# A change to a kernel

A Trainium2 kernel in raw Bass. Each change is traced through the code before it is run; then its result is given, and at the end why.

## The inputs

From the reference program:

~~~python
D_MODEL = 1024
BATCH = 1
SEQ = 512
DEPTH = 2
GRID_W = 64
CTX_LEN = 256
Q_BLOCK = 128
EPS = 1e-6
ROPE_BASE = 10000.0
H_A = 8
Q_LORA = 384
KV_LORA = 256
NOPE_A = 64
ROPE_A = 32
V_A = 64
H_B = 4
DH_B = 64
V_B = 2 * DH_B
D_FF = 2816
CONV_W = 3
QKV_B = H_B * 2 * DH_B
IN_W = Q_LORA + KV_LORA + ROPE_A + 3 * QKV_B + 2 * D_MODEL
N_EVEN = (DEPTH + 1) // 2
N_ODD = DEPTH // 2
POOL_WINDOWS = (2, 4, 8, 16)
POOL_GROUPS = 4
POOL_WIDTH = D_MODEL // 2
POOL_GDIM = POOL_WIDTH // POOL_GROUPS
SGU_GROUPS = 4
SGU_WIDTH = D_MODEL // 2
SGU_GDIM = SGU_WIDTH // SGU_GROUPS
SGU_CHUNK = 128
EVEN_IN = POOL_WIDTH + 2 * SGU_WIDTH
EVEN_MIX = POOL_WIDTH + SGU_WIDTH
NSA_HEADS = 8
NSA_KV_GROUPS = 2
NSA_HPG = NSA_HEADS // NSA_KV_GROUPS
NSA_HEAD_DIM = 64
NSA_WIDTH = NSA_HEADS * NSA_HEAD_DIM
NSA_KV_WIDTH = NSA_KV_GROUPS * NSA_HEAD_DIM
CMP_BLOCK = 32
CMP_STRIDE = 16
CMP_HIDDEN = 128
SEL_BLOCK = 64
SEL_TOPK = 16
WINDOW = 512
FORCE_SCORE = 1.0e4
ROPE_THETA = 500000.0
def setup_inputs(seed=0):
    out = dict(first_inputs(seed))
    for name, value in second_inputs(seed + 1).items():
        if name != "x":
            out[name + "_2"] = value
    return out
def setup_inputs(seed=0):
    import zlib
    import numpy as np
    out = dict(_drawn_inputs(seed))
    spreads = {}
    factors = {'g_mix': 8.0,
     'g_ffn': 3.745,
     'g_q': 8.0,
     'g_kv': 8.0,
     'lam_q1': 7.201,
     'lam_k1': 8.0,
     'lam_q2': 6.692,
     'lam_k2': 7.873,
     'g_sub': 8.0,
     'conv_b': 8.0,
     'ev_sgu_ln_b_2': 6.504,
     'od_cmp_k_pos_2': 8.0}
    for name, (base, spread) in spreads.items():
        noise = np.random.default_rng([zlib.crc32(name.encode()), seed]).standard_normal(out[name].shape)
        drawn = base * np.exp(spread * noise) if base else spread * noise
        out[name] = __import__('jax').numpy.asarray(drawn.astype(out[name].dtype))
    for name, factor in factors.items():
        out[name] = (out[name] * factor).astype(out[name].dtype)
    return out
~~~

## The kernel

This version passes the check below. Parts that the changes do not touch are left out, as marked.

~~~python
import math
from contextlib import ExitStack
import concourse.bass as bass
import numpy as np
from concourse import mybir
P = 128
D = 1024
DC = D // P
N_LAT, N_CTX = 512, 256
N_TOK = N_LAT + N_CTX
CTX, LAT = (0, N_CTX), (N_CTX, N_TOK)
DEPTH = 2
GRID_W = 64
EPS = 1e-6
H_A, NOPE_A, ROPE_A, V_A = 8, 64, 32, 64
Q_LORA, KV_LORA = 384, 256
H_B, DH_B = 4, 64
F = 2816
FC = F // P
QKV_B = H_B * 2 * DH_B
Z_CQ, Z_CKV, Z_KR = 0, Q_LORA, Q_LORA + KV_LORA
Z_DQ = Z_KR + ROPE_A
Z_DK, Z_DV = Z_DQ + QKV_B, Z_DQ + 2 * QKV_B
Z_GA = Z_DQ + 3 * QKV_B
Z_GB = Z_GA + D
POOL_WINDOWS = (2, 4, 8, 16)
GC = 4
T2 = 512
TT = T2 // P
NSA_H, NSA_G, NSA_D = 8, 2, 64
CMP_BLOCK, CMP_STRIDE = 32, 16
N_CMP = (T2 - CMP_BLOCK) // CMP_STRIDE + 1
SEL_BLOCK, SEL_TOPK, WINDOW = 64, 16, 512
NSA_ROPE, NSA_THETA = NSA_D // 4, 500000.0
RET_H, RET_D, RET_THETA = 4, 128, 10000.0
O_Q = 0
O_KC, O_VC, O_KS, O_VS, O_KW, O_VW = (512 + 128 * i for i in range(6))
O_GT = 512 + 768
O_RQ = O_GT + 3 * NSA_H
O_RK, O_RV, O_RG = O_RQ + 512, O_RQ + 1024, O_RQ + 1536
assert SEL_TOPK >= T2 // SEL_BLOCK and WINDOW >= T2
MASKED = -1.0e30
ADA_ON_PE = (0, 2, 4)
ALU = mybir.AluOpType
ACT = mybir.ActivationFunctionType
AX = mybir.AxisListType
# ... lines 47 to 49 left out
SLOT = 2048
N_SLOTS = 2
HALF_FC = FC // 2
HEAD_Q, HEAD_KV = (NOPE_A + ROPE_A) * Q_LORA // P, (NOPE_A + V_A) * KV_LORA // P
BANK = 512
def blocks_of(name):
    def step(start, end, width):
        return [[(a, min(a + width, end))] for a in range(start, end, width)]
    if name == "w_ada":
# ... lines 59 to 85 left out
ROWS = {"w_ada": D, "w_in": D, "w_uq": Q_LORA, "w_ukv": KV_LORA, "w_br": 512, "w_out": D, "w_up": D,
        "w_down": F // 2, "ffn_up": D, "ffn_down": F // 2, "ev_w_in": D, "ev_w_out": D, "od_w_in": D, "od_w_out": D,
        "cmp_w1": CMP_BLOCK * NSA_D}
LAYERS = {n: 1 if n[:3] in ("ev_", "od_") else DEPTH for n in ROWS}
LAYERS["w_down"] = LAYERS["ffn_down"] = 2 * DEPTH
def block_table(name):
    nk, at, out = ROWS[name] // P, 0, []
    for _ in range(LAYERS[name]):
        for ranges in blocks_of(name):
            w = sum(b - a for a, b in ranges)
            out.append((at, nk, w))
            at += P * nk * w
    return out, at
# ... lines 99 to 102 left out
def columns(spec):
    at, out = 0, {}
    for name, n in spec:
        out[name] = (at, at + n)
        at += n
    return out, at
# ... lines 109 to 118 left out
    def matmul(*a, **k):
        return lambda e: e.matmul(*a, **k)
    @staticmethod
    def transpose(*a, **k):
        return lambda e: e.transpose(*a, **k)
    @staticmethod
    def activation(*a, **k):
        return lambda e: e.activation(*a, **k)
    @staticmethod
    def tensor_tensor(*a, **k):
        return lambda e: e.tensor_tensor(*a, **k)
    @staticmethod
    def tensor_scalar(*a, **k):
        return lambda e: e.tensor_scalar(*a, **k)
    @staticmethod
    def scalar_tensor_tensor(*a, **k):
        return lambda e: e.scalar_tensor_tensor(*a, **k)
    @staticmethod
    def tensor_reduce(*a, **k):
        return lambda e: e.tensor_reduce(*a, **k)
    @staticmethod
    def tensor_copy(*a, **k):
        return lambda e: e.tensor_copy(*a, **k)
    @staticmethod
    def reciprocal(*a, **k):
        return lambda e: e.reciprocal(*a, **k)
    @staticmethod
    def memset(*a, **k):
        return lambda e: e.memset(*a, **k)
    @staticmethod
    def tensor_tensor_reduce(*a, **k):
        return lambda e: e.tensor_tensor_reduce(*a, **k)
    @staticmethod
    def bn_stats(*a, **k):
        return lambda e: e.bn_stats(*a, **k)
    @staticmethod
    def bn_aggr(*a, **k):
        return lambda e: e.bn_aggr(*a, **k)
    @staticmethod
    def affine_select(*a, **k):
        return lambda e: e.affine_select(*a, **k)
class Line:
    def __init__(self, sem, in_turn=False):
        self.sem, self.count, self.steps, self.seen = sem, 0, [], {}
        self.in_turn = in_turn
    def wait(self, *tickets):
        for t in tickets:
            if t is None or self.seen.get(id(t[0]), 0) >= t[1]:
                continue
            self.seen[id(t[0])] = t[1]
            self.steps.append(lambda e, t=t: e.wait_ge(t[0], t[1]))
    def do(self, step, *after):
        self.wait(*after)
        if self.in_turn:
            self.wait(self.last)
        self.count += 1
        self.steps.append(lambda e: step(e).then_inc(self.sem, 1))
        return self.sem, self.count
    def silent(self, step):
        self.steps.append(step)
    def dma(self, dst, src, loaded):
        self.steps.append(lambda e: e.dma_start(dst, src).then_inc(loaded, 16))
    @property
    def last(self):
        return (self.sem, self.count) if self.count else None
    def run(self, engine):
        for step in self.steps:
            step(engine)
class Layout:
    def __init__(self, arena, start, end):
        self.arena, self.at, self.end = arena, start, end
    def __call__(self, *shape):
        n = int(np.prod(shape))
        a = self.at
        self.at += n
        assert self.at <= self.end, (self.at, self.end)
        v = self.arena[:, a:a + n]
        if len(shape) == 2:
            return v.rearrange("p (a b) -> p a b", a=shape[0])
        if len(shape) == 3:
            return v.rearrange("p (a b c) -> p a b c", a=shape[0], b=shape[1])
        return v
def build(nc, dram, out, plan, stop=None):
    with ExitStack() as ctx:
# ... lines 203 to 205 left out
        ws = ctx.enter_context(nc.sbuf_tensor("split_weights", [P, N_SLOTS * 2 * SLOT], F32R))
        ws = ws[:, :].rearrange("p (i s n) -> p i s n", i=N_SLOTS, s=2)
        hs = ctx.enter_context(nc.sbuf_tensor("split_inputs", [P, 2 * DC * N_TOK], F32R))
        with nc.sbuf_tensor("before_hidden", [P, hid_at], F32), \
                nc.sbuf_tensor("split_hidden", [P, 2 * HALF_FC * N_TOK], F32R) as hid:
            pass
        arena = ctx.enter_context(nc.sbuf_tensor("arena", [P, arena_n], F32))
        psum = ctx.enter_context(nc.psum_tensor("psum", [P, 8 * BANK], F32))
        def sem(name):
            return ctx.enter_context(nc.semaphore(name))
# ... lines 216 to 220 left out
        def small_load(dst, src, *after):
            small = small_load.sem[small_load.n % 12]
            k = small_load.n // 12 + 1
            small_load.n += 1
            sp.wait(*after, (small, 16 * (k - 1)) if k > 1 else None)
            sp.dma(dst, src, small)
            return small, 16 * k
        small_load.sem = [sem(f"small_{i}") for i in range(12)]
        small_load.n = 0
        bank_free = {b: [] for b in range(8)}
        def take(b):
            pe.wait(*bank_free[b])
            bank_free[b] = []
            return psum[:, b * BANK:(b + 1) * BANK]
        class Ring:
            def __init__(self, banks):
                self.banks, self.n = banks, 0
            def next(self):
                b = self.banks[self.n % len(self.banks)]
                self.n += 1
                return b, take(b)
        def mm(dst, pairs, *after, each=()):
            pe.wait(*after)
            n = len(pairs)
            for i, (l, r) in enumerate(pairs):
                if each:
                    pe.wait(each[i])
                if i < n - 1:
                    pe.silent(op.matmul(dst, l, r, start=(i == 0), stop=False))
            return pe.do(op.matmul(dst, l, r, start=(n == 1), stop=True))
        def gather():
            marks = [q.last for q in (pe, act, dve, pool)]
            for q in (pe, act, dve, pool):
                q.wait(*marks)
            return marks
        def split(hi, lo, x, t, *free):
            t_hi = act.do(op.activation(hi, x, ACT.Copy), t, *free)
            t_lo = dve.do(op.tensor_tensor(lo, x, hi.bitcast(F32), ALU.subtract), t, t_hi, *free)
            return t_hi, t_lo
        def mm3(dst, pairs, *after, each=()):
            return mm(dst, [x for l, r in pairs for x in ((l[0], r[0]), (l[0], r[1]), (l[1], r[0]))], *after,
                      each=[t for t in each for _ in range(3)])
# ... lines 263 to 272 left out
            def __init__(self, name, layer, block, is_split):
                at, nk, w = tables[name][layer * per_layer[name] + block]
                assert nk * w <= SLOT
                self.slot, freed = raw_free.pop(0)
                raw_n[self.slot] += 1
                self.nk, self.w, self.is_split = nk, w, is_split
                self.raw = raw[self.slot][:, 0:nk * w]
                sp.wait(*freed)
                sp.dma(self.raw, dram[name][at:at + P * nk * w].rearrange("(p n) -> p n", p=P),
                       slot_sem[self.slot])
                self.ready = [(slot_sem[self.slot], 16 * raw_n[self.slot])]
            def prepare(self):
                if not self.is_split:
                    self.v = self.raw.rearrange("p (k w) -> p k w", k=self.nk)
                    return
                self.place, freed = split_free.pop(0)
                hi, lo = (ws[:, self.place, s, 0:self.nk * self.w] for s in range(2))
                self.ready = split(hi, lo, self.raw, self.ready[0], *freed)
                raw_free.append((self.slot, self.ready))
                self.hi, self.lo = (x.rearrange("p (k w) -> p k w", k=self.nk) for x in (hi, lo))
            def part(self, k, a, b):
                if not self.is_split:
                    return self.v[:, k, a:b]
                return self.hi[:, k, a:b], self.lo[:, k, a:b]
            def free(self, ticket):
                if self.is_split:
                    split_free.append((self.place, [ticket]))
                else:
                    raw_free.append((self.slot, [ticket]))
        planned = [0]
        def run_ahead():
            while raw_free and plan is not None and planned[0] < len(plan):
                loads.append(Block(*plan[planned[0]]))
                planned[0] += 1
            while loads and len(prepared) < 2 and (split_free or not loads[0].is_split):
                b = loads.pop(0)
                b.prepare()
                prepared.append(b)
                while raw_free and plan is not None and planned[0] < len(plan):
                    loads.append(Block(*plan[planned[0]]))
                    planned[0] += 1
        def Weights(name, layer, block, is_split=True):
            used.append((name, layer, block, is_split))
            if plan is None:
                b = Block(*used[-1])
                b.prepare()
                return b
            assert plan[len(used) - 1] == used[-1]
            if not prepared:
                run_ahead()
            b = prepared.pop(0)
            run_ahead()
            return b
# ... lines 326 to 331 left out
        t_ident = small_load(ident, dram["ident"])
        t_ones = pool.do(op.memset(ones, 1.0))
        eps_col = common(1)
        t_eps = pool.do(op.memset(eps_col, EPS))
        for q in (pe, act, dve, pool):
            q.wait(t_ident, t_eps)
        wide = common(2, D)
        row_all = common(2 * T2)
        row = row_all.rearrange("p (a b) -> p a b", a=2)
        rstd = common(2, T2)
        vec2 = common(DEPTH, NV2)
        vecx = common(NV2X)
        vec = common(DEPTH, NV1)
        common_end = common.at
        row_n, row_free, row_owner = [0], [[], []], [None, None]
        def next_row():
            i = row_n[0] % 2
            row_n[0] += 1
            if row_owner[i]:
                row_owner[i].flush()
            return i, row[:, i, :]
        rstd_free = [[], []]
        def rsqrt(out, total, n, *after, eps=None):
            eps = eps_col if eps is None else eps
            t = act.do(op.activation(out, total, ACT.Ln, bias=eps, scale=1.0 / n), *after)
            return act.do(op.activation(out, out, ACT.Exp, scale=-0.5), t)
        class Squares:
            def __init__(self, n, width, which=0):
                self.n, self.width, self.which, self.c, self.pending = n, width, which, 0, []
                self.bank, self.ps = 6 + which, None
            def add(self, view, *after):
                i, s = next_row()
                s = s[:, 0:view.shape[1]]
                t = act.do(op.activation(s, view, ACT.Square), *after, *row_free[i])
                self.pending.append((i, s, t))
                row_owner[i] = self
            def flush(self):
                for i, s, t in self.pending:
                    if self.ps is None:
                        self.ps = take(self.bank)[:, 0:s.shape[1]]
                    pe.wait(t)
                    self.t = pe.do(op.matmul(self.ps, ones, s, start=(self.c == 0), stop=(self.c == self.n - 1)))
                    self.c += 1
                    row_free[i] = [self.t]
                    row_owner[i] = None
                self.pending = []
            def finish(self):
                self.flush()
                assert self.c == self.n
                r = rstd[:, self.which, 0:self.ps.shape[1]]
                t = rsqrt(r, self.ps, self.width, self.t, *rstd_free[self.which])
                bank_free[self.bank].append(t)
                return r, t
        def norm(src, n, width, ranges, emit, *after):
            done = {}
            for k, (a, b) in enumerate(ranges):
                sq = Squares(n, width, k)
                for c in range(n):
                    sq.add(src[:, c, a:b], *after)
                    sq.flush()
                done |= apply_norm(sq, n, a, b, emit)
            return done
        def apply_norm(sq, n, a, b, emit):
            r, t = sq.finish()
            done = {(c, a): emit(c, a, b, r, t) for c in range(n)}
            rstd_free[sq.which] = [dve.last, pool.last]
            return done
        lay = Layout(arena, common_end, arena_n)
        X = lay(DC, N_TOK)
        HS = hs[:, :].rearrange("p (s c t) -> p s c t", s=2, c=DC)
        HIDS = hid[:, :].rearrange("p (s c t) -> p s c t", s=2, c=HALF_FC)
        def h_part(k, a, b):
            return HS[:, 0, k, a:b], HS[:, 1, k, a:b]
        h_ready = {}
        def h_each(a):
            start = max(x for _, x in h_ready if x <= a)
            return [h_ready[c, start] for c in range(DC)]
        def hid_part(k, a, b):
            return HIDS[:, 0, k, a:b], HIDS[:, 1, k, a:b]
        const = lay(NK1)
        mods = [lay(6 * DC, 2) for _ in range(2)]
        gain = lay(2, DC, 2)
        lam_s = lay(DEPTH, 5)
        gsub_s = lay(DEPTH)
        region = lay.at
        def kc(name):
            a, b = K1[name]
            return const[:, a:b]
        def vc(name, j=0):
            return vec[:, layer, C1[name][0] + j:C1[name][0] + j + 1]
        all_banks = Ring(list(range(6)))
        t_silu = act.do(op.activation(silu_c, silu_c, ACT.Silu), t_c)
        scratch = Layout(arena, region, arena_n)
        first_w, t_first_w = [scratch(SLOT) for _ in range(8)], []
        for blk in range(8):
            at, nk, w = tables["w_ada"][blk]
            t_first_w.append(small_load(first_w[blk], dram["w_ada"][at:at + P * nk * w].rearrange("(p n) -> p n", p=P)))
            if blk == 0:
                t_wide = small_load(wide, dram["c_wide"])
            if blk == 5:
                x_src = dram["x_t"].rearrange("(c p) t -> p c t", p=P)
                t_x = {(c, a): small_load(X[:, c:c + 4, a:b], x_src[:, c:c + 4, a:b])
                       for a, b in (LAT, CTX) for c in (0, 4)}
        t_wide = act.do(op.activation(wide, wide, ACT.Silu), t_wide)
        def ada_pe(layer, blk):
            w = first_w[blk].rearrange("p (k n) -> p k n", k=DC)
            b, ps = all_banks.next()
            for j in range(2):
                t = mm(ps[:, 2 * j:2 * j + 2],
                       [(w[:, k, j * P:(j + 1) * P], silu_c[:, k, :]) for k in range(DC)], t_first_w[blk], t_silu)
            t = act.do(op.activation(
                mods[layer][:, 2 * blk:2 * blk + 2, :], ps[:, 0:4].rearrange("p (a b) -> p a b", b=2), ACT.Copy), t)
            bank_free[b].append(t)
            return t
        def ada_dot(layer, c, s, wt, *ready):
            t = dve.do(op.tensor_tensor_reduce(row_all, wt, wide[:, s, :], 1.0, 0.0, ALU.mult, ALU.add,
                                               mods[layer][:, c, s:s + 1]), *ready, t_wide,
                       *row_free[0], *row_free[1])
            row_free[0] = row_free[1] = [t]
            return t
        def ada_block(layer, blk, streams):
            w = Weights("w_ada", layer, blk, False)
            wt = w.raw.rearrange("p (j k) -> p j k", j=2)
            for j in range(2):
                t_dot = None
                if streams == 2 or j == 0:
                    t_dot = ada_dot(layer, 2 * blk + j, 0, wt[:, j, :], *w.ready)
                    yield
                if streams == 2 or j == 1:
                    s = streams - 1
                    t = pool.do(op.tensor_tensor(wt[:, j, :], wt[:, j, :], wide[:, s, :], ALU.mult), *w.ready,
                                t_wide, t_dot)
                    yield
                    t = act.do(op.activation(wt[:, j, :], wt[:, j, :], ACT.Copy,
                                             accum_out=mods[layer][:, 2 * blk + j, s:s + 1]), t)
            w.free(t)
            ada_ticket[layer] = [t, dve.last]
        def mods_done(layer, groups, streams, *after):
            m = mods[layer]
            for g in groups:
                for s in range(streams):
                    v = m[:, g * DC:(g + 1) * DC, s]
                    a = C1["b_ada"][0] + g * DC
                    t = dve.do(op.tensor_tensor(v, v, vec[:, layer, a:a + DC], ALU.add), *after)
            return t
        def mod(layer, g, c, s):
            return mods[layer][:, g * DC + c, s:s + 1]
        def make_gain(which, layer, g, gname, streams, t):
            a = C1[gname][0]
            for s in range(streams):
                t = dve.do(op.scalar_tensor_tensor(
                    out=gain[:, which, :, s], in0=mods[layer][:, g * DC:(g + 1) * DC, s], scalar=1.0,
                    in1=vec[:, layer, a:a + DC], op0=ALU.add, op1=ALU.mult), t)
            return t
        def modulate(layer, which, shift_group, t_mod):
            def emit(c, a, b, r, t):
                s = 0 if (a, b) == LAT else 1
                i, y = next_row()
                y = y[:, 0:b - a]
                t = dve.do(op.scalar_tensor_tensor(
                    out=y, in0=X[:, c, a:b], scalar=gain[:, which, c, s:s + 1], in1=r,
                    op0=ALU.mult, op1=ALU.mult), t, *row_free[i], t_mod)
                shift = mod(layer, shift_group, c, s)
                hi, lo = h_part(c, a, b)
                t_hi = act.do(op.activation(hi, y, ACT.Identity, bias=shift), t)
                t_lo = dve.do(op.scalar_tensor_tensor(out=lo, in0=y, scalar=shift, in1=hi.bitcast(F32),
                                                      op0=ALU.add, op1=ALU.subtract), t_hi)
                row_free[i] = [t_lo]
                return t_lo
            return emit
        t_vec = small_load(vec, dram["vec1"].rearrange("l p n -> p l n"))
        lam_q, lam_k, lam_p = scratch(2, 2, 64), scratch(2, 2, 64), scratch(2, 2, 64)
        t_l1 = small_load(lam_q, dram["lam"][:, 0].rearrange("l p a n -> p l a n"))
        t_l2 = small_load(lam_k, dram["lam"][:, 1].rearrange("l p a n -> p l a n"))
        ada_ticket = {}
        for blk in range(8):
            if blk in ADA_ON_PE:
                t = ada_pe(0, blk)
                continue
            for j in range(2):
                for s in range(2):
                    t2 = ada_dot(0, 2 * blk + j, s, first_w[blk][:, j * D:(j + 1) * D], t_first_w[blk])
        first = [t, t2]
        squares = {}
        for k, (a, b) in enumerate((LAT, CTX)):
            squares[a] = Squares(DC, D, k)
            for c in range(DC):
                squares[a].add(X[:, c, a:b], t_x[c // 4 * 4, a])
                squares[a].flush()
        t_const = small_load(const, dram["const1"])
        t_v2 = small_load(vec2, dram["vec2"].rearrange("l p n -> p l n"))
        t_vx = small_load(vecx, dram["vec2x"])
        for q in (pe, act, dve, pool):
            q.wait(t_vec, t_const, t_v2, t_vx)
        t = dve.do(op.tensor_tensor(lam_p, lam_q, lam_k, ALU.mult), t_l1, t_l2)
        t = dve.do(op.tensor_reduce(lam_s[:, :, 0:2], lam_p, AX.X, ALU.add), t)
        t = act.do(op.activation(lam_s[:, :, 2:4], lam_s[:, :, 0:2], ACT.Exp), t)
        lam_inits = [0.8 - 0.6 * math.exp(-0.3 * l) for l in range(DEPTH)]
        for l, lam_init in enumerate(lam_inits):
            t_lam = dve.do(op.scalar_tensor_tensor(
                out=lam_s[:, l, 4:5], in0=lam_s[:, l, 3:4], scalar=-lam_init, in1=lam_s[:, l, 2:3], op0=ALU.add,
                op1=ALU.subtract), t)
        for layer in range(DEPTH):
            last = layer == DEPTH - 1
            both = [LAT, CTX]
            mine = [LAT] if last else both
            lam_init = lam_inits[layer]
            t_gs = dve.do(op.tensor_scalar(gsub_s[:, layer:layer + 1], vc("g_sub"), 1.0 - lam_init, None, ALU.mult))
            t = mods_done(layer, [0, 1], 2, *first)
            t_mod = make_gain(0, layer, 1, "g_mix", 2, t)
            if plan is not None and not prepared:
                run_ahead()
            for a, b in both:
                h_ready |= apply_norm(squares[a], DC, a, b, modulate(layer, 0, 0, t_mod))
            lay = Layout(arena, region, arena_n)
            CQ, CKV = lay(Q_LORA // P, N_TOK), lay(KV_LORA // P, N_TOK)
            KR = lay(N_TOK)
            QH, KH = lay(2, N_TOK), lay(2, N_TOK)
            VH = [lay(6, P) for _ in range(2)]
            PR = lay(4, N_TOK)
            PT = lay(2, N_TOK)
            OA = lay(4, N_TOK)
            OB = arena[:, region:region + 4 * N_TOK].rearrange("p (c t) -> p c t", c=4)
            assert Q_LORA + KV_LORA >= 4 * P
            rope_tmp = lay(2, N_LAT)
            head_w = [lay(HEAD_Q + HEAD_KV) for _ in range(2)]
            def in_place(view, gname):
                def emit(c, a, b, r, t):
                    return dve.do(op.scalar_tensor_tensor(
                        out=view[:, c, a:b], in0=view[:, c, a:b], scalar=vc(gname, c), in1=r,
                        op0=ALU.mult, op1=ALU.mult), t)
                return emit
            compressed = []
            for parts, dst, ranges, gname in ((((0, 0, 2), (1, 2, 1)), CQ, mine, "g_q"), (((2, 0, 2),), CKV, both, "g_kv")):
                n = dst.shape[1]
                sqs = {a: Squares(n, n * P, k) for k, (a, b) in enumerate(ranges)}
                for blk, m0, mn in parts:
                    w = Weights("w_in", layer, blk)
                    for m in range(mn):
                        for a, b in ranges:
                            bank, ps = all_banks.next()
                            t = mm3(ps[:, 0:b - a], [(w.part(k, m * P, (m + 1) * P), h_part(k, a, b)) for k in range(DC)],
                                    *w.ready, each=h_each(a))
                            sqs[a].flush()
                            t = act.do(op.activation(dst[:, m0 + m, a:b], ps[:, 0:b - a], ACT.Copy), t)
                            bank_free[bank].append(t)
                            sqs[a].add(dst[:, m0 + m, a:b], t)
                    w.free(pe.last)
                for a, b in ranges:
                    compressed += apply_norm(sqs[a], n, a, b, in_place(dst, gname)).values()
            kr = slice(NOPE_A, NOPE_A + ROPE_A)
            w = Weights("w_in", layer, 3)
            for a, b in both:
                bank, ps = all_banks.next()
                t = mm3(ps[0:kr.stop, 0:b - a], [(w.part(k, 0, kr.stop), h_part(k, a, b)) for k in range(DC)], *w.ready,
                        each=h_each(a))
                t = act.do(op.activation(KR[kr, a:b], ps[kr, 0:b - a], ACT.Copy), t)
                bank_free[bank].append(t)
            w.free(pe.last)
            rope_n = [0]
            rope_free = [None, None]
            t_kr_ctx = act.last
            def rope(view, rows, rot, cos, sin, ring, t_in):
                i = rope_n[0] % 2
                rope_n[0] += 1
                bank, ps = ring.next()
                tmp = rope_tmp[rows, i, :]
                t = mm(ps[rows, :], [(rot[rows, 0:rows.stop - rows.start], view)], t_in)
                t2 = dve.do(op.tensor_tensor(tmp, ps[rows, :], sin[rows, :], ALU.mult), t, rope_free[i])
                bank_free[bank].append(t2)
                t = dve.do(op.tensor_tensor(view, view, cos[rows, :], ALU.mult), t)
                t = dve.do(op.tensor_tensor(view, view, tmp, ALU.add), t, t2)
                rope_free[i] = t
                return t
            t_kr = rope(KR[kr, N_CTX:N_TOK], kr, kc("rot_a"), kc("cos_a"), kc("sin_a"), all_banks, act.last)
            pe.wait(t_kr, *compressed)
            gen = Ring([4, 5, 7])
            O_BANK = 6
            head_ready, v_ready = {}, {}
            buf_free = [[], []]
            heads = [("A", h) for h in range(H_A)] + [("B", h) for h in range(H_B)]
            def ada_jobs():
                for blk in range(8, 24):
                    yield from ada_block(layer, blk, len(mine))
                if not last:
                    for blk in range(8):
                        yield from ada_block(layer + 1, blk, 2)
            ada_steps = ada_jobs()
            ob_norm, ob_ready, oa_ready = [], [], []
            def norm_ob():
                while ob_norm:
# ... lines 623 to 631 left out
                    t = dve.do(op.scalar_tensor_tensor(out=ob, in0=ob, scalar=gsub_s[:, layer:layer + 1], in1=s,
                                                       op0=ALU.mult, op1=ALU.mult), t, t_gs)
                    row_free[i] = [t]
                    ob_ready.append(t)
            head_w_loaded = {}
            def load_head_w(h, *after):
                head_w_loaded[h] = []
                for name, a, n_ in (("w_uq", 0, HEAD_Q), ("w_ukv", HEAD_Q, HEAD_KV)):
                    at, _, _ = tables[name][layer * H_A + h]
                    head_w_loaded[h].append(small_load(head_w[h % 2][:, a:a + n_], dram[name][at:at + P * n_].rearrange(
                        "(p n) -> p n", p=P), *after))
            for h in range(2):
                load_head_w(h, act.last, dve.last, pe.last)
            def pieces(n):
# ... lines 646 to 650 left out
                def project(dst, m, a, b, product, pairs, *w_ready):
                    bank, ps = gen.next()
                    t = product(ps[0:m, 0:b - a], pairs, *w_ready)
                    t = act.do(op.activation(dst[0:m, a:b], ps[0:m, 0:b - a], ACT.Copy), t, *buf_free[i])
                    bank_free[bank].append(t)
                    return t
                def proj_a():
                    d = NOPE_A + ROPE_A
                    both_w, loaded = head_w[i], head_w_loaded[h]
                    w_q = both_w[:, 0:HEAD_Q].rearrange("p (k n) -> p k n", k=Q_LORA // P)
                    w_kv = both_w[:, HEAD_Q:HEAD_Q + HEAD_KV].rearrange("p (k n) -> p k n", k=KV_LORA // P)
                    for a, b in mine:
                        t = project(q, d, a, b, mm, [(w_q[:, kk, :], CQ[:, kk, a:b]) for kk in range(3)], *loaded)
                        if (a, b) == LAT:
                            tr = t
                        ready.append(t)
                        yield
                    for a, b in both:
                        ready.append(project(k, NOPE_A, a, b, mm,
                                             [(w_kv[:, kk, 0:NOPE_A], CKV[:, kk, a:b]) for kk in range(2)]))
                    if h < 2:
                        ready.append(pool.do(op.tensor_copy(k[kr, :], KR[kr, :]), t_kr, t_kr_ctx, *buf_free[i]))
                    yield
                    ready.append(rope(q[kr, N_CTX:N_TOK], kr, kc("rot_a"), kc("cos_a"), kc("sin_a"), gen, tr))
                    bank, ps = gen.next()
                    for t6 in range(6):
                        t = mm(ps[:, t6 * V_A:(t6 + 1) * V_A],
                               [(CKV[:, kk, t6 * P:(t6 + 1) * P], w_kv[:, kk, NOPE_A:]) for kk in range(2)])
                    if h + 2 < H_A:
                        load_head_w(h + 2, t)
                    t = dve.do(op.tensor_copy(
                        v[:, :, 0:V_A], ps[:, 0:6 * V_A].rearrange("p (t e) -> p t e", t=6)), t, *buf_free[i])
                    bank_free[bank].append(t)
                    v_ready[n] = [t]
                    yield
                def proj_b():
                    w = Weights("w_in", layer, 4 + 2 * h)
                    for a, b in mine:
                        t = project(q, P, a, b, mm3, [(w.part(kk, 0, P), h_part(kk, a, b)) for kk in range(DC)], *w.ready)
                        ready.append(t)
# ... lines 691 to 699 left out
                    w.free(pe.last)
                    ready.append(rope(q[:, N_CTX:N_TOK], slice(0, P), kc("rot_b"), kc("cos_b"), kc("sin_b"), gen, tq))
                    ready.append(rope(k[:, N_CTX:N_TOK], slice(0, P), kc("rot_b"), kc("cos_b"), kc("sin_b"), gen, tk))
                    yield
                    w = Weights("w_in", layer, 5 + 2 * h)
# ... lines 705 to 721 left out
            def next_stat():
                i = stat_n[0] % n_stat
                stat_n[0] += 1
                return i, stats[:, i, :]
            def softmax_rows(s_ps, n, scale, p_dst, p_free, t_scores, s_bank, accum, accum_free):
                si, st = next_stat()
                t = dve.do(op.tensor_reduce(st[:, 0:1], s_ps[:, 0:n], AX.X, ALU.max), t_scores, stat_free[si])
                t = dve.do(op.tensor_scalar(st[:, 1:2], st[:, 0:1], -scale, None, ALU.mult), t)
                t = act.do(op.activation(p_dst[:, 0:n], s_ps[:, 0:n], ACT.Exp, bias=st[:, 1:2], scale=scale,
                                         accum_out=accum), t, p_free, accum_free)
                for b in s_bank:
                    bank_free[b].append(t)
                stat_free[si] = t
                return t
# ... lines 736 to 805 left out
            def values(u):
                n, kind, h, (ra, rb), qt, nkeys = u["n"], u["kind"], u["h"], u["rng"], u["qt"], u["nk"]
                i, j, kt, pt = n % 2, u["i"] % 2, nkeys // P, u["pt"]
                if qt == 0:
                    take(O_BANK)
                o = psum[:, O_BANK * BANK:(O_BANK + 1) * BANK]
                if kind == "A":
                    r0 = (h % 2) * V_A
                    o = o[r0:r0 + V_A, :]
                def v_of(x):
                    return VH[i][:, x, 0:V_A] if kind == "A" else VH[i][:, x, :]
                t = mm(o[:, qt * P:(qt + 1) * P],
                       [(v_of(x), pt[:, x * P:(x + 1) * P]) for x in range(kt)], *u["copied"], *v_ready[n])
                pt_free[j] = t
                if u["last_of_range"]:
                    w_ = rb - ra
                    if kind == "A":
                        t1 = act.do(op.activation(OA[r0:r0 + V_A, h // 2, ra:rb], o[:, 0:w_], ACT.Copy), t)
                        oa_ready.append(t1)
                    else:
                        t1 = act.do(op.activation(OB[:, h, ra:rb], o[:, 0:w_], ACT.Copy), t)
                        ob_norm.append((h, ra, rb, t1))
                    bank_free[O_BANK].append(t1)
                if u["last_of_head"]:
                    buf_free[i] = [t]
# ... lines 831 to 849 left out
            def load_br(m, *after):
                at, nk, w = tables["w_br"][layer * DC + m]
                br_loaded[m] = small_load(w_br[m % 2], dram["w_br"][at:at + P * nk * w].rearrange(
                    "(p k n) -> p k n", p=P, k=nk), *after)
# ... lines 854 to 889 left out
            MG = lay2(DC, N_TOK)
            PG = lay2(4, N_TOK)
# ... lines 892 to 896 left out
            for m in range(DC):
                wg = Weights("w_in", layer, 4 + 2 * H_B + m)
                for a, b in mine:
# ... lines 900 to 903 left out
                    for g in range(2):
# ... lines 905 to 917 left out
                        sums.append(t)
                    t = pool.do(op.tensor_tensor(
                        MG[:, m, a:b], prods[:, 2 * i, 0:n_], prods[:, 2 * i + 1, 0:n_], ALU.add), *sums)
                    sg_free[i] = [t, t]
                    merged[m, a] = t
                wg.free(pe.last)
                if m + 2 < DC:
                    load_br(m + 2, pe.last)
            squares = {a: Squares(DC, D, k) for k, (a, b) in enumerate(mine)}
            for pair in range(DC // 2):
                w = Weights("w_out", layer, pair, False)
                for j in range(2):
                    m = 2 * pair + j
                    for a, b in mine:
                        s = 0 if (a, b) == LAT else 1
                        bank, ps = all_banks.next()
                        t = mm(ps[:, 0:b - a], [(w.part(k, j * P, (j + 1) * P), MG[:, k, a:b]) for k in range(DC)],
                               *w.ready, each=[merged[k, a] for k in range(DC)])
                        squares[a].flush()
                        t = dve.do(op.scalar_tensor_tensor(
                            out=X[:, m, a:b], in0=ps[:, 0:b - a], scalar=mod(layer, 2, m, s), in1=X[:, m, a:b],
                            op0=ALU.mult, op1=ALU.add), t)
                        bank_free[bank].append(t)
                        squares[a].add(X[:, m, a:b], t)
                w.free(pe.last)
            assert region <= hid_at
            lay = Layout(arena, hid_at + 2 * HALF_FC * N_TOK, arena_n)
            ya, yb = lay(2, N_LAT), lay(2, N_LAT)
            for a, b in mine:
                h_ready |= apply_norm(squares[a], DC, a, b, modulate(layer, 1, 3, t_mod))
            y_free = [[], []]
            step = 0
            hid_ready = {}
            for half in range(2):
                for m in range(HALF_FC):
                    w = Weights("w_up", layer, half * HALF_FC + m)
                    for a, b in mine:
                        n_ = b - a
                        i = step % 2
                        step += 1
                        conv = []
                        for g, y in ((0, ya), (1, yb)):
# ... lines 960 to 964 left out
                            t = act.do(op.activation(
                                yv, ps[:, 0:n_], ACT.Identity, bias=vc("conv_b", ch), scale=vc("conv_w", 2 * FC + ch)),
                                t, *y_free[i])
                            t = dve.do(op.scalar_tensor_tensor(
# ... lines 969 to 976 left out
                        t = act.do(op.activation(ya_, ya_, ACT.Silu), conv[0])
                        t = pool.do(op.tensor_tensor(ya_, ya_, yb_, ALU.mult), t, conv[1])
                        y_free[i] = split(*hid_part(m, a, b), ya_, t)
                        hid_ready[m, a] = y_free[i][1]
                    w.free(pe.last)
                if half == 1:
                    squares = {a: Squares(DC, D, k) for k, (a, b) in enumerate(mine)}
                for m in range(DC):
                    w = Weights("w_down", 2 * layer + half, m)
                    for a, b in mine:
                        s = 0 if (a, b) == LAT else 1
                        bank, ps = all_banks.next()
# ... lines 989 to 1004 left out
        X = Layout(arena, arena_n - DC * T2, arena_n)(DC, T2)
# ... lines 1006 to 1011 left out
        MX = Layout(arena, common_end, common_end + DC * T2)(DC, T2)
        HIDS2 = hid[:, 0:2 * HALF_FC * T2].rearrange("p (s c t) -> p s c t", s=2, c=HALF_FC)
        def hid2_part(k, a, b):
            return HIDS2[:, 0, k, a:b], HIDS2[:, 1, k, a:b]
        t_con2 = small_load(con2, dram["const2"], *marks)
        def v2(name, j=0):
            return vec2[:, layer, C2[name][0] + j:C2[name][0] + j + 1]
        def vx(name, j=0, n=1):
            return vecx[:, C2X[name][0] + j:C2X[name][0] + j + n]
        def k2(name):
            a, b = K2[name]
            return con2[:, a:b]
        ALL = (0, T2)
        def emit_final(c, a, b, r, t):
            return dve.do(op.scalar_tensor_tensor(out=X[:, c, :], in0=X1[:, c, a:b], scalar=vx("g_final", c),
                                                           in1=r, op0=ALU.mult, op1=ALU.mult), t)
        def new_squares(src, each):
            sq = Squares(DC, D)
            for c in range(DC):
                sq.add(src[:, c, 0:T2], each[c])
                sq.flush()
            return sq
# ... lines 1034 to 1039 left out
        else:
            squares[N_CTX].flush()
            for c in range(DC):
                dve.do(op.tensor_copy(X[:, c, :], X1[:, c, N_CTX:N_TOK]), act.last, dve.last)
        def pre_norm(squares, gname):
            def emit(c, a, b, r, t):
                i, y = next_row()
                t = dve.do(op.scalar_tensor_tensor(
                    out=y, in0=X[:, c, :], scalar=v2(gname, c), in1=r, op0=ALU.mult, op1=ALU.mult), t, *row_free[i])
                row_free[i] = split(*h_part(c, 0, T2), y, t)
                return row_free[i][1]
            return apply_norm(squares, DC, *ALL, emit)
        def post_norm(squares, gname):
            def emit(c, a, b, r, t):
                t = dve.do(op.scalar_tensor_tensor(
                    out=MX[:, c, :], in0=MX[:, c, :], scalar=v2(gname, c), in1=r, op0=ALU.mult, op1=ALU.mult), t)
                return pool.do(op.tensor_tensor(X[:, c, :], X[:, c, :], MX[:, c, :], ALU.add), t)
            ready = apply_norm(squares, DC, *ALL, emit)
            return new_squares(X, [ready[c, 0] for c in range(DC)])
        def project(w, col, x, consume, nk=DC):
            bank, ps = all_banks.next()
            if w.is_split:
                each = h_each(0) if x is h_part else [hid_ready[k, 0] for k in range(nk)]
                t = mm3(ps, [(w.part(k, col, col + P), x(k, 0, T2)) for k in range(nk)], *w.ready, each=each)
            else:
                t = mm(ps, [(w.part(k, col, col + P), x[:, k, :]) for k in range(nk)], *w.ready)
            bank_free[bank].append(consume(ps, t))
        def copy_to(dst):
            return lambda ps, t: act.do(op.activation(dst, ps, ACT.Copy), t)
        def out_linear(name, x):
            sq = Squares(DC, D)
            for pair in range(DC // 2):
                w = Weights(name, 0, pair, False)
                for j in range(2):
                    project(w, j * P, x, copy_to(MX[:, 2 * pair + j, :]))
                    sq.flush()
                    sq.add(MX[:, 2 * pair + j, :], act.last)
                w.free(pe.last)
            return sq
        def token_major(w, width, consume):
            for tt in range(TT):
                bank, ps = all_banks.next()
                t = mm3(ps[:, 0:width], [(h_part(k, tt * P, (tt + 1) * P), w.part(k, 0, width)) for k in range(DC)],
                        *w.ready, each=h_each(0))
                bank_free[bank].append(consume(tt, ps[:, 0:width], t))
        def even_mixer():
            L1 = Layout(arena, work1.at, work1.end)
            L2 = Layout(arena, work2.at, mixer_end)
            Y = L2(DC, T2)
            A, U, V = L1(GC, T2), L1(GC, T2), L1(TT, T2)
            gb, bs, wst, pw = L2(2, T2), L2(GC, P), L2(GC, P), L2(GC, P)
            S = [L2(T2) for _ in range(4)]
# ... lines 1092 to 1185 left out
        def rotary_tables():
            lay = Layout(arena, hid_at + 2 * HALF_FC * T2 + 2 * T2, mixer_end)
            posf = lay(T2)
            tmp = [lay(T2) for _ in range(3)]
            t = small_load(posf.bitcast(I32), dram["positions"], dve.last, act.last, pe.last, pool.last)
            t = dve.do(op.tensor_copy(tmp[0], posf.bitcast(I32)), t)
            t = dve.do(op.tensor_copy(posf, tmp[0]), t)
            yield
            for _ in angle_tables(cosn, sinn, posf, k2("freq_n"), tmp, t):
                yield
            for _ in angle_tables(cosr, sinr, posf, k2("freq_r"), tmp, rotary_done[-1]):
                yield
        def odd_mixer():
            L1 = Layout(arena, work1.at, work1.end)
            L2 = Layout(arena, work2.at, mixer_end)
            Y = L2(DC, T2)
# ... lines 1202 to 1204 left out
            Q = L1(4, T2)
            KC, VC = L1(T2), L1(T2)
            KS, KW = L1(2, T2), L1(2, T2)
            VS, VW = L1(TT, P), L1(TT, P)
# ... lines 1209 to 1211 left out
            GT = L2(TT, 24)
            KCT = L2(2, N_CMP + 1)
            VCT = L2(2, NSA_D)
            hcmp = L2(4, 32)
            bias = L2(8)
            PR = L2(2, 2, T2)
            PC = L2(2, 32)
            PT = L2(2, 2, T2)
            PCT = L2(2, P)
# ... lines 1221 to 1224 left out
            def rope2(view, rot, cosv, sinv, t_in):
                i = rt_n[0] % 3
                rt_n[0] += 1
                bank, ps = all_banks.next()
                t = mm(ps, [(rot, view)], t_in)
                t2 = dve.do(op.tensor_tensor(rt[i], ps, sinv, ALU.mult), t, rt_free[i], t_n, t_r)
                bank_free[bank].append(t2)
                t = pool.do(op.tensor_tensor(view, view, cosv, ALU.mult), t, t_n, t_r)
                t = pool.do(op.tensor_tensor(view, view, rt[i], ALU.add), t, t2)
                rt_free[i] = t
                return t
# ... lines 1236 to 1249 left out
            KX = PR[:, 0, 0, :]
# ... lines 1251 to 1257 left out
            KY = PR[:, 0, 1, :]
# ... lines 1259 to 1311 left out
            OBANK = 5
# ... lines 1313 to 1405 left out
            RQ, RK, RV = L1(4, T2), L1(4, T2), L1(TT, T2)
            DEC = L2(RET_H, T2)
            eps5 = L2(1)
            ST = L2(2, TT, T2)
            GS = [cosn, sinn]
            RO = tmp3[0:2]
# ... lines 1412 to 1505 left out
        if stop is None or stop[0] == "b2":
            for layer in range(DEPTH):
# ... lines 1508 to 1518 left out
                if stop == ("b2", layer):
                    break
        sp.wait(*[q.last for q in (dve, pool, act)])
        sp.dma(out.rearrange("(c p) t -> p c t", p=P), X, out_sem)
        sp.wait((out_sem, 16))
# ... lines 1524 to 1528 left out
        def _(e):
            sp.run(e)
        @block.tensor
        def _(e):
            pe.run(e)
        @block.scalar
        def _(e):
            act.run(e)
        @block.vector
        def _(e):
            dve.run(e)
        @block.gpsimd
        def _(e):
            pool.run(e)
def const_arrays():
    f32 = np.float32
    def axial(dr):
# ... lines 1546 to 1548 left out
        cols = np.tile(np.arange(GRID_W), N_LAT // GRID_W).astype(f32)
# ... lines 1550 to 1558 left out
    def put(arr, cols, name, rows, v):
        a, _ = cols[name]
        arr[rows, a:a + v.shape[1]] = v
# ... lines 1562 to 1592 left out
    def inv(theta, dim):
        e = (np.arange(0, dim, 2, dtype=f32) / f32(dim)).astype(f32)
        return (f32(1.0) / (f32(theta) ** e)).astype(f32)
# ... lines 1596 to 1600 left out
    put(two, K2, "freq_r", slice(0, P), np.tile(inv(RET_THETA, RET_D), 2)[:, None])
# ... lines 1602 to 1611 left out
def pack(name, layers):
    nk, parts = ROWS[name] // P, []
    for w in layers:
        for ranges in blocks_of(name):
            for_block = np.concatenate([w[:, a:b] for a, b in ranges], axis=1)
            parts.append(for_block.reshape(nk, P, -1).transpose(1, 0, 2).reshape(-1))
    return np.concatenate(parts)
def cols_of(v):
    return np.ascontiguousarray(v.reshape(-1, P).T)
def spread(v):
    return np.ascontiguousarray(np.broadcast_to(v[None], (P, *v.shape)))
# ... lines 1623 to 1663 left out
def kernel(**inputs):
# ... lines 1665 to 1668 left out
    for _ in range(2):
        nc = bacc.Bacc("TRN2", target_bir_lowering=False, num_devices=1,
                       dynamic_dma_scratch_size=64)
        dram = {n: nc.dram_tensor(n + "_dram", a.shape, mybir.dt.from_np(a.dtype), kind="ExternalInput").ap()
                for n, a in arrays.items()}
        out = nc.dram_tensor("out_dram", (D, T2), F32, kind="ExternalOutput").ap()
# ... lines 1675 to 1677 left out
STOP = None
~~~

## The check

Each version is built for the chip and then run in the instruction-level simulator with its race detector on. The run must end, and the outputs must be finite and agree with the reference within bounds. A version can fail by a data race, a semaphore race, a deadlock, NaN or inf, wrong values, a read of memory that it has not written, or a refusal by the build. The simulator fills memory that was never written with NaN and refuses most reads of bytes that still belong to an earlier tile. The race detector takes semaphore waits and drains, with what follows from them, as order. Queue order serves between TensorE's matmuls and transposes, except in the row-tile case below; on another engine it does not order a compute instruction's write after an earlier compute instruction's read, whatever the distance. It also counts as data races, when nothing orders them, two engines on one PSUM bank and 32-partition quadrant, reads included; two matmuls from different row tiles of one tiling mode into one bank and quadrant; and two Pool instructions in which different Q7 cores both read or both write the same 16 partitions, the cores being counted from each operand's start partition. A wait on an engine's compute instruction covers its earlier compute instructions. Most reads of SBUF or PSUM bytes last written under another tensor's name are refused, padding included.

## Change 1, to the kernel above

~~~diff
--- before.py
+++ after.py
@@ -358,7 +358,7 @@
         class Squares:
             def __init__(self, n, width, which=0):
                 self.n, self.width, self.which, self.c, self.pending = n, width, which, 0, []
-                self.bank, self.ps = 6 + which, None
+                self.bank, self.ps, self.t_log = 6 + which, None, None
             def add(self, view, *after):
                 i, s = next_row()
                 s = s[:, 0:view.shape[1]]
@@ -375,13 +375,18 @@
                     row_free[i] = [self.t]
                     row_owner[i] = None
                 self.pending = []
-            def finish(self):
+            def log(self):
                 self.flush()
                 assert self.c == self.n
                 r = rstd[:, self.which, 0:self.ps.shape[1]]
-                t = rsqrt(r, self.ps, self.width, self.t, *rstd_free[self.which])
-                bank_free[self.bank].append(t)
-                return r, t
+                self.t_log = act.do(op.activation(r, self.ps, ACT.Ln, bias=eps_col, scale=1.0 / self.width), self.t,
+                                    *rstd_free[self.which])
+                bank_free[self.bank].append(self.t_log)
+            def finish(self):
+                if self.t_log is None:
+                    self.log()
+                r = rstd[:, self.which, 0:self.ps.shape[1]]
+                return r, act.do(op.activation(r, r, ACT.Exp, scale=-0.5), self.t_log)
         def norm(src, n, width, ranges, emit, *after):
             done = {}
             for k, (a, b) in enumerate(ranges):
@@ -443,10 +448,11 @@
                 mods[layer][:, 2 * blk:2 * blk + 2, :], ps[:, 0:4].rearrange("p (a b) -> p a b", b=2), ACT.Copy), t)
             bank_free[b].append(t)
             return t
-        def ada_dot(layer, c, s, wt, *ready):
-            t = dve.do(op.tensor_tensor_reduce(row_all, wt, wide[:, s, :], 1.0, 0.0, ALU.mult, ALU.add,
-                                               mods[layer][:, c, s:s + 1]), *ready, t_wide,
-                       *row_free[0], *row_free[1])
+        def ada_dot(layer, c, s, wt, *ready, junk=None):
+            dot = [wt, wide[:, s, :], 1.0, 0.0, ALU.mult, ALU.add, mods[layer][:, c, s:s + 1]]
+            if junk is not None:
+                return dve.do(op.tensor_tensor_reduce(junk, *dot), *ready, t_wide, dve.last)
+            t = dve.do(op.tensor_tensor_reduce(row_all, *dot), *ready, t_wide, *row_free[0], *row_free[1])
             row_free[0] = row_free[1] = [t]
             return t
         def ada_block(layer, blk, streams):
@@ -500,6 +506,7 @@
                 return t_lo
             return emit
         t_vec = small_load(vec, dram["vec1"].rearrange("l p n -> p l n"))
+        junk = scratch(D)
         lam_q, lam_k, lam_p = scratch(2, 2, 64), scratch(2, 2, 64), scratch(2, 2, 64)
         t_l1 = small_load(lam_q, dram["lam"][:, 0].rearrange("l p a n -> p l a n"))
         t_l2 = small_load(lam_k, dram["lam"][:, 1].rearrange("l p a n -> p l a n"))
@@ -510,7 +517,8 @@
                 continue
             for j in range(2):
                 for s in range(2):
-                    t2 = ada_dot(0, 2 * blk + j, s, first_w[blk][:, j * D:(j + 1) * D], t_first_w[blk])
+                    t2 = ada_dot(0, 2 * blk + j, s, first_w[blk][:, j * D:(j + 1) * D], t_first_w[blk],
+                                 junk=junk)
         first = [t, t2]
         squares = {}
         for k, (a, b) in enumerate((LAT, CTX)):
@@ -541,6 +549,7 @@
             t_mod = make_gain(0, layer, 1, "g_mix", 2, t)
             if plan is not None and not prepared:
                 run_ahead()
+            squares[N_CTX].log(), squares[0].log()
             for a, b in both:
                 h_ready |= apply_norm(squares[a], DC, a, b, modulate(layer, 0, 0, t_mod))
             lay = Layout(arena, region, arena_n)
@@ -577,6 +586,8 @@
                             bank_free[bank].append(t)
                             sqs[a].add(dst[:, m0 + m, a:b], t)
                     w.free(pe.last)
+                for a, b in ranges:
+                    sqs[a].log()
                 for a, b in ranges:
                     compressed += apply_norm(sqs[a], n, a, b, in_place(dst, gname)).values()
             kr = slice(NOPE_A, NOPE_A + ROPE_A)
@@ -669,7 +680,7 @@
                         ready.append(project(k, NOPE_A, a, b, mm,
                                              [(w_kv[:, kk, 0:NOPE_A], CKV[:, kk, a:b]) for kk in range(2)]))
                     if h < 2:
-                        ready.append(pool.do(op.tensor_copy(k[kr, :], KR[kr, :]), t_kr, t_kr_ctx, *buf_free[i]))
+                        ready.append(dve.do(op.tensor_copy(k[kr, :], KR[kr, :]), t_kr, t_kr_ctx, *buf_free[i]))
                     yield
                     ready.append(rope(q[kr, N_CTX:N_TOK], kr, kc("rot_a"), kc("cos_a"), kc("sin_a"), gen, tr))
                     bank, ps = gen.next()
@@ -943,6 +954,8 @@
             assert region <= hid_at
             lay = Layout(arena, hid_at + 2 * HALF_FC * N_TOK, arena_n)
             ya, yb = lay(2, N_LAT), lay(2, N_LAT)
+            for a, b in mine:
+                squares[a].log()
             for a, b in mine:
                 h_ready |= apply_norm(squares[a], DC, a, b, modulate(layer, 1, 3, t_mod))
             y_free = [[], []]
~~~

### Trace

1. Hunks in order.
 - `Squares.__init__` gains `t_log`.
 - `finish` is divided into `log` (flush, Ln from bank 6 or 7 into `rstd`) and an in-place Exp. `bank_free` now gets the Ln ticket.
 - `ada_dot` gains `junk`, an alternative elementwise output ordered by `dve.last`.
 - `junk = scratch(D)` is placed ahead of `lam_q`, `lam_k`, `lam_p`, moving them by 1024 floats. The first dots pass it.
 - `squares[N_CTX].log(), squares[0].log()` precede the layer's modulation. Similar log loops precede the `CQ`/`CKV` norms and the FFN norm.
 - The `KR` to `k[kr, :]` copy for heads 0 and 1 moves from pool to dve.

2. Log and finish. Ln reads `self.ps` after `self.t`, the ticket of the last ones-matmul, and writes `rstd[:, which, ...]` after `rstd_free[which]`. Exp reads and writes the same `r` after `self.t_log`, so the ACT read-after-write has a semaphore wait. `finish` returns the Exp ticket, and each emitter's dve op waits on it. Could PE overwrite bank 6 early, now that Ln rather than Exp frees it? Exp touches SBUF only, and Ln is the last PSUM reader. `take` waits on that ticket before the next start. The Trainium skill's PSUM page makes bank and quadrant the unit of collision, and this wait covers the whole bank. Closed.

3. Do two logs made before either finish clobber each other? In the first squares LAT has `which` 0 and bank 6, CTX has `which` 1 and bank 7. In the compression stage `enumerate(ranges)` gives 0 and 1, or only 0 when `mine = [LAT]`. The FFN squares use `enumerate(mine)`. So `rstd` slots and banks differ within each pair. `CKV` squares are created after `apply_norm` of `CQ`, and their Ln waits on `rstd_free`, which that call set to `[dve.last, pool.last]`. That covers the last dve readers of r. In layer 1 slot 1 is skipped by `CQ`, so its guard is the one from the modulation, also after its last reader. The Exp that writes a slot follows the Ln that already waited on the guard, and no reader of the old value comes between. Closed by `*rstd_free[self.which]`.

4. Counts and keys. `LAT` starts at 256 = N_CTX and `CTX` at 0, so both keys exist in layer 0. At layer 1 the dictionary came from layer 0's second half with `mine = both`, again keys 256 and 0. Each gets n = 8 adds; some of the down-projection lines are left out, but the old `finish` had the same `assert self.c == self.n` in this place. For `CQ`, parts of 2 and 1 give c = 3; for `CKV`, 2 gives c = 2. A pending row at the last add is flushed inside `log`. Previously a CTX pending row could be flushed by `next_row` during LAT modulation; now it is flushed by its own `log`, which sets `row_owner[i] = None` and `row_free[i]` to the matmul ticket. The next row writer waits on that ticket. Nothing is counted twice, because `self.pending = []`, and `finish` skips `log` once `t_log` is set.

5. Other users of `finish`: `norm` and the second model's `apply_norm` call it without a previous log. Then `t_log is None` and `log` runs first, with `self.ps` set by flush before r is cut. The plain `squares[N_CTX].flush()` after the layers does not conflict. `rsqrt` remains defined for other users.

6. Does the earlier log weaken protection of `HS`? ACT writes `hi` after dve's y, which waits on r, which waits on Exp, Ln and the squares' matmul. That PE matmul is after the PE reads of `HS` by the preceding projections. The chain has the same PE end as before. Closed.

7. The dot with junk. Old call: `row_all, wt, wide, 1.0, 0.0, mult, add, mods column`; new list `dot` keeps this order after the output. `row_all` had 2*512 = 1024 elements; `junk` has 1024, as do `wt` and `wide`. First trip, blk 1, j 0, s 0: `dve.last` is possibly None, and `wait` skips None. Second trip: dve waits for its own preceding ticket, ordering the write-after-write on `junk`. Last trip, blk 7, j 1, s 1: column 15, `t2` is its ticket. `first = [t, t2]` still covers the dve columns by t2 and the PE columns by the ACT ticket t. Every input has `t_first_w[blk]` and `t_wide`.

8. What went with `row_free`? With junk these dots no longer touch `row`, and `row_free` stays empty until squares use it. The first Square writes row 0 with no guard, but `row` has had no earlier access. The third add waits on the first add's ones-matmul through flush. `ones` is covered on PE because `t_eps` is a later pool ticket. Closed.

9. Placement of `junk`. Scratch offsets from region: weights 0 to 16384, junk 16384 to 17408, lam_q to 17664, lam_k to 17920, lam_p to 18176. The layer layout sums: CQ 2304, CKV 3840, KR 4608, QH 6144, KH 7680, VH 9216, PR 12288, PT 13824, OA 16896, rope_tmp 17920, head_w 19008. The passing layout already needs at least 19008, so 18176 fits under `arena_n`.

10. Are the moved overlaps ordered? `junk` now lies under the end of OA and the start of rope_tmp. ACT writes OA after PE value matmuls, long after PE waited on `h_each`, dve tickets later than all dots. rope_tmp is written by dve after a PE matmul t in the same chain, so the same-queue write after the lam_q read is also ordered by semaphore. lam_p lies under head_w[0]; could its DMA load overtake the reduction reading lam_p? `load_head_w(h, act.last, dve.last, pe.last)` waits on dve, later than that reduction. All these bytes are under the name arena, `junk` is never read, and lam_q/lam_k are DMA-written and waited on by `t_l1, t_l2`. Closed.

11. The copy on dve. `k[kr, :]` and `KR[kr, :]` are SBUF fp32, partitions 64 to 95, 768 elements: legal for VectorE, one input. It waits on `t_kr` (dve rope result), `t_kr_ctx` (ACT) and `buf_free[i]`. Both halves of KR are therefore written. Is the destination still held by something of layer 0 when `buf_free` is fresh in layer 1? `t_kr` follows PE rotation, which follows the `h_each` chain from layer 0's residual output, so PE reads of the old bytes are over. Pool accesses of layer 0 fed those PE results or were awaited by `split`, so losing pool's queue position loses no order. The scores lines are partly left out, but the ticket still goes in `ready`, as rope's dve tickets do. Heads 2 to 7 keep rows 64 to 95 because the k projection writes `dst[0:m]` with m = 64.

12. Can these waits form a cycle? Every added ticket was issued earlier in the one building order: `dve.last`, `t_log`, `t_kr` and `t_kr_ctx`. The order of `Weights` calls is unchanged, so the plan comparison of the second build holds. No new semaphore or DMA is introduced; small-load numbering is unchanged.

13. Weighing. No fault was found. The riskiest new accesses are the moved lam_p under the head_w load, closed by `dve.last` in `load_head_w`, and the paired logs, closed by separate `which` slots and `*rstd_free[self.which]`. The arithmetic of Ln then Exp is the same. The forecast is that the version passes.

Verdict before the run: it passes the check (chance of passing: 94 in 100).

### Result

The version passed the check.

## Why change 1 passed

A near version failed with a data race:

~~~text
RaceCondition: Single-core race (core 0)
WRITE(arena) without proper synchronization with prior op WRITE(arena) which is DVE instruction #1, but this WRITE is only synchronized with DVE instructions through #0.
Prior Instruction I-22525 : DVE TENSOR_TENSOR_REDUCE wait:S[act_done]>=2 out=[dt.float32@arena_set+34173:[[36800, 128], [1, 1024]], dt.float32@arena_set+17557:[[36800, 128], [1, 1]]] in=[dt.float32@arena_set+19837:[[36800, 128], [1, 1024]], dt.float32@arena_set+4405:[[36800, 128], [1, 1024]], 0, 1] isa_opcode=174 verify=True op_name=TENSOR_TENSOR_REDUCE rd1_en=True subdim=0 shape=CustomDveShape.TTSS imm2=0.0 row=1 perf_max=0 stateful=False 
[cut]
~~~

From that version to this one:

~~~diff
--- before.py
+++ after.py
@@ -452,5 +452,5 @@
             dot = [wt, wide[:, s, :], 1.0, 0.0, ALU.mult, ALU.add, mods[layer][:, c, s:s + 1]]
             if junk is not None:
-                return dve.do(op.tensor_tensor_reduce(junk, *dot), *ready, t_wide)
+                return dve.do(op.tensor_tensor_reduce(junk, *dot), *ready, t_wide, dve.last)
             t = dve.do(op.tensor_tensor_reduce(row_all, *dot), *ready, t_wide, *row_free[0], *row_free[1])
             row_free[0] = row_free[1] = [t]
~~~

The easiest place to break was the shared `junk` output. Every first-block dot outside `ADA_ON_PE` writes all 1024 floats of it, back to back on the Vector engine: five blocks, two columns, two streams, 20 writes of the same bytes. The old call was ordered through `row_free`: each dot set `row_free[0] = row_free[1] = [t]` and the next waited on it. The junk path drops that, so the wait must come from elsewhere. In this version it is `dve.last` in `return dve.do(op.tensor_tensor_reduce(junk, *dot), *ready, t_wide, dve.last)`.

The near version lacks only that argument. Its message names a `WRITE(arena)` against a prior `WRITE(arena)` by DVE instruction #1, a `TENSOR_TENSOR_REDUCE` whose first output is 1024 float32 elements, with the later write synchronized only through #0. The later instruction is cut, so it is likely the second dot on `junk`. Deciding rule, from the message and the terms of the check: off TensorE, a same-engine write after write needs a semaphore wait or an explicit drain. The Trainium skill's Vector engine page says that the DRAIN does not make a same-engine read-after-write safe; for two writes it does not state a rule.

The other new order, both Ln steps before both Exp steps, holds because the pair uses separate `which` slots and banks 6 and 7, and Ln waits on `*rstd_free[self.which]`.

On a chip. No chip run of this version is shown, and a pass in the simulator leaves that open.

The trace in hindsight. The forecast was right. Step 7 decided it: "dve waits for its own preceding ticket, ordering the write-after-write on `junk`", which is exactly what the near version lacks. Step 8 is false in "The first Square writes row 0 with no guard, but `row` has had no earlier access" only if something printed touched `row` before; nothing printed does, so it stands. Step 9's sums recount correctly: 18176 against 19008. Steps 4 and 11 lean on left-out down-projection and scores lines. The pass settles for the checker the moved `lam_p` under `head_w` and the copy moved to dve.

To carry over. When outputs on one engine are redirected to a shared scratch buffer nobody reads, check that each write still waits on the previous write's semaphore, since the old buffer's free list may have supplied that order.
